# A change to a kernel

A Trainium2 kernel in raw Bass. Each change is traced through the code before it is run; then its result is given, and at the end why.

## The inputs

From the reference program:

~~~python
D_MODEL = 1024
BATCH = 1
SEQ = 512
DEPTH = 2
N_MEM = 256
HEAD_DIM = 64
ROPE_DIM = HEAD_DIM // 4
ROPE_THETA = 500000.0
RMS_EPS = 1e-6
N_TOK_HEADS = 12
N_MEM_HEADS = 4
MIX_WIDTH = (N_TOK_HEADS + N_MEM_HEADS) * HEAD_DIM
MEM_Q = N_MEM_HEADS * HEAD_DIM
D_FF = ((8 * D_MODEL // 3 + 255) // 256) * 256
Q_BLOCK = 128
DSA_KV_RANK = 128
DSA_NOPE = HEAD_DIM - ROPE_DIM
IDX_HEADS = 8
IDX_DIM = 64
DSA_TOPK_MAX = 256
DSA_COLS = [N_TOK_HEADS * HEAD_DIM, DSA_KV_RANK, ROPE_DIM,
            IDX_HEADS * IDX_DIM, IDX_DIM, IDX_HEADS, MEM_Q]
NSA_GROUPS = 2
NSA_HPG = N_TOK_HEADS // NSA_GROUPS
CMP_LEN = 32
CMP_STRIDE = 16
CMP_HIDDEN = 128
SLC_LEN = 64
SLC_TOP_MAX = 16
WIN = 512
NSA_Q_BLOCK = 64
FORCE_SCORE = 1e9
NSA_KV = NSA_GROUPS * HEAD_DIM
NSA_COLS = [N_TOK_HEADS * HEAD_DIM, NSA_KV, NSA_KV, NSA_KV, NSA_KV, NSA_KV, NSA_KV,
            N_TOK_HEADS * 3, MEM_Q]
N_A = (DEPTH + 1) // 2
N_B = DEPTH // 2
N_MIXERS = 2
N_GLA_LAYERS = (DEPTH + 1) // 2
def setup_inputs(seed=0):
    out = dict(first_inputs(seed))
    for name, value in second_inputs(seed + 1).items():
        if name != "x":
            out[name + "_2"] = value
    return out
def setup_inputs(seed=0):
    import zlib
    import numpy as np
    out = dict(_drawn_inputs(seed))
    spreads = {}
    factors = {'mem_norm': 8.0,
     'dsa_ckv_norm': 4.453,
     'nsa_cmp_pos_k': 64.0,
     'gla_b_gate_up_2': 8.0,
     'swa_sinks_2': 8.0,
     'ffn_norm': 3.913,
     'nsa_cmp_pos_v': 5.606,
     'nsa_cmp_k_w1': 4.038,
     'nsa_cmp_k_w2': 3.84}
    for name, (base, spread) in spreads.items():
        noise = np.random.default_rng([zlib.crc32(name.encode()), seed]).standard_normal(out[name].shape)
        drawn = base * np.exp(spread * noise) if base else spread * noise
        out[name] = __import__('jax').numpy.asarray(drawn.astype(out[name].dtype))
    for name, factor in factors.items():
        out[name] = (out[name] * factor).astype(out[name].dtype)
    return out
~~~

## The kernel

This version passes the check below. Parts that the changes do not touch are left out, as marked.

~~~python
from contextlib import ExitStack
import numpy as np
import concourse.bass as bass
from concourse import mybir
F32 = mybir.dt.float32
F32R = mybir.dt.float32r
BF16 = mybir.dt.bfloat16
I32 = mybir.dt.int32
ALU = mybir.AluOpType
ACT = mybir.ActivationFunctionType
AX = mybir.AxisListType
P = 128
SEQ, D, N_MEM, DEPTH = 512, 1024, 256, 2
KT = D // P
# ... lines 15 to 33 left out
GAINS = ["attn0", "attn1", "ffn0", "ffn1", "final", "mem0", "mem1", "mixpre0", "mixpre1", "mixpost0",
         "mixpost1", "mlppre0", "mlppre1", "mlppost0", "mlppost1", "swa_b_out", "swa_b_q"]
# ... lines 36 to 42 left out
SWA_TILES = ["sq0", "sq1", "sk0", "sk1", "sv"] + [f"sq{j}" for j in range(2, KT)]
AFTER_SV = "sq2"
def plan():
# ... lines 46 to 48 left out
    jobs += [(f"q0.{j}", 1) for j in range(6)]
    jobs += [(f"mk0.{j}", 1) for j in range(2)] + [("mv0", 2)]
    jobs += [(f"rope.q0.{j}", 0) for j in range(6)]
# ... lines 52 to 95 left out
JOB, CHUNK, SMALL = {}, {}, {}
_chunks = _small = 0
for _n, (_name, _c) in enumerate(JOBS):
    JOB[_name], CHUNK[_name], SMALL[_name] = _n, _chunks, _small
# ... lines 100 to 104 left out
GAINED = ["mlppre0", "mixpre1", "mlppre1"]
FOLLOWED = {"mixpost0": "mlppre0", "mlppost0": "mixpre1", "mixpost1": "mlppre1"}
ROOTED = ["final", "mlppost0", "mixpre1", "mlppost1"]
FIRST = {"attn0": "ckv", "mem0": "qidx3", "mem1": "widx", "ffn0": "up0.0", "attn1": "kc0", "ffn1": "up1.0", "mixpre0": "glr",
         "mlppre0": "mup00.0", "mixpre1": "sq0", "mlppre1": "mup10.0"}
SUMS = ["attn0", "mem", "ffn0", "attn1", "ffn1", "final", "mixpost0", "mlppre0", "mlppost0",
        "mixpre1", "mixpost1", "mlppre1", "mlppost1"]
SUMMED = ["mixpost0", "mlppost0", "mixpost1", "mlppost1"]
NORMS = ["attn0", "mem0", "mem1", "ffn0", "attn1", "ffn1", "mixpre0"]
UNITS = [("dsa", 48), ("mem0", 16), ("nsa0", 54), ("nsa1", 54), ("mem1", 16), ("swa0", 32), ("swa1", 32)]
UNIT0 = {n: sum(c for _, c in UNITS[:k]) for k, (n, _) in enumerate(UNITS)}
STAGED = {"dsa": 0, "mem0": 12, "nsa0": 16, "nsa1": 22, "mem1": 28, "swa0": 32, "swa1": 40}
PER_PAIR = {n: 18 if n.startswith("nsa") else 8 for n, _ in UNITS}
STREAMS = [[("dsa", 6, 0), ("mem0", 1, 0), ("mem0", 1, 1)],
           [("nsa0", 3, 0), ("nsa1", 3, 0), ("mem1", 1, 0), ("mem1", 1, 1)],
           [("swa0", 4, 0), ("swa1", 4, 0)]]
def attention_unit(kind, u):
    if kind.startswith("nsa"):
        hh, r = divmod(u, 9)
        return (hh, (r - 1) // 2, 1 + (r - 1) % 2) if r else (hh, 0, 0)
# ... lines 125 to 133 left out
def attention_stream(eng, passes, begin, pair_of_heads):
    for n, (kind, pairs, pair) in enumerate(passes):
        per = PER_PAIR[kind]
        follow = passes[n + 1] if n + 1 < len(passes) else None
        if n == 0:
            begin(lambda u: (kind, pair, u, 0))
        if pairs > 1:
            with eng.Fori(0, pairs - 1) as i:
                pair_of_heads(per, lambda u: (kind, pair, u, i) if u < per else (kind, pair, u - per, i + 1))
        def at(u):
            if u < per:
                return kind, pair, u, pairs - 1
            return (follow[0], follow[2], u - per, 0) if follow else None
        pair_of_heads(per, at)
# ... lines 148 to 155 left out
def program(nc, A):
    with ExitStack() as ctx:
# ... lines 158 to 165 left out
        sq = sb("sq", [P, 2, SEQ])
# ... lines 167 to 196 left out
        def norm_tile(k):
            return (tmp, sq)[k // 2 % 2][:, k % 2, :]
        relu_l, weighed, rope_t0 = sq, [diag, spare], tmp
        prob, probT = tmp, sq
# ... lines 201 to 208 left out
        with layer0, ExitStack() as s:
            q_dsa = sb("q_dsa", [P, TOK_HEADS, SEQ], F32R, s)
            k_dsa = [sb(f"k_dsa_{part}", [P, SEQ], F32R, s) for part in ("hi", "lo")]
# ... lines 212 to 214 left out
            with ExitStack() as s2:
                q0 = sb("q0", [P, 6, SEQ], where=s2)
# ... lines 217 to 230 left out
        with ExitStack() as s:
            q1 = sb("q1", [P, 6, SEQ], where=s)
            qmem1 = sb("qmem1", [P, 2, SEQ], where=s)
            k_nsa = [sb(f"k_nsa_{part}", [P, 4, SEQ], F32R, s) for part in ("hi", "lo")]
# ... lines 235 to 278 left out
        with ExitStack() as s:
            sq_q = sb("sq_q", [P, KT, SEQ], where=s)
            sk = sb("sk", [P, 2, SEQ], where=s)
            sv = sb("sv", [P, TT, P], where=s)
            k_swa = [sb(f"k_swa_{part}", [P, 2, SEQ], F32R, s) for part in ("hi", "lo")]
# ... lines 284 to 309 left out
        hi_ready, lo_ready = sem("hi_ready"), sem("lo_ready")
# ... lines 311 to 329 left out
        q_staged, pos0_staged = sem("q_staged"), sem("pos0_staged")
        q_rounded, q_split, k_rounded, k_split = sem("q_rounded"), sem("q_split"), sem("k_rounded"), sem("k_split")
# ... lines 332 to 352 left out
        def wait_product(eng, name, later=0):
            chunks = dict(JOBS)[name]
            if chunks:
                eng.wait_ge(chunks_used, CHUNK[name] + chunks + later)
# ... lines 357 to 360 left out
        ROPES = ["kidx"] + [f"qidx{j}" for j in range(4)] + ["dsa_k"] + [f"q0.{j}" for j in range(6)] + \
                [f"{s}{g}" for s in ("ks", "kw") for g in range(2)] + [f"q1.{j}" for j in range(6)]
        def rope_tile(name):
# ... lines 364 to 370 left out
            if name.startswith("q0."):
                t = q0[:, int(name[3]), :]
# ... lines 373 to 377 left out
        def output_of(kind):
            return {"dsa": o_tok0, "mem0": o_tok0, "nsa0": o_tok1, "nsa1": o_tok1, "mem1": o_tok1}.get(kind, o_tok2)
        def split_queries(kind):
            return {"dsa": (q_dsa, 0, 0), "nsa0": (q_nsa, 0, 6), "nsa1": (q_nsa, 6, 6), "swa0": (q_swa, 0, 12), "swa1": (q_swa, 8, 12)}[kind]
        def staged(kind):
            return {"d": q_stage0, "n": q_stage1, "s": q_stage2}[kind[0]]
        def both_heads(kind, j, tile):
            q = split_queries(kind)[0]
            for hh in range(2):
                rows, others = slice(HD * hh, HD * hh + HD), slice(HD - HD * hh, P - HD * hh)
                yield tile[rows, :], q[rows, 2 * j + hh, :], q[others, 2 * j + hh, :]
        block = ctx.enter_context(nc.Block())
        @block.sync
        def _(sp):
            def load(t, per=0, i=0):
                if per or t >= RAW:
                    sp.wait_ge(lo_ready, t - RAW + 1 + per * i)
# ... lines 395 to 411 left out
        def _(pool):
            def rest(t, per=0, i=0):
                pool.wait_ge(hi_ready, t + 1 + per * i)
                nc.gpsimd.tensor_tensor(w_lo[:, t % RING, :], w_raw[:, t % RAW, :],
                                        w_hi[:, t % RING, :].bitcast(F32), ALU.subtract).then_inc(lo_ready, 1)
            def rests(t, end):
                while t < end and t % RING:
                    rest(t)
                    t += 1
                loops = (end - t) // RING
                if loops:
                    with pool.Fori(0, loops) as i:
                        for u in range(RING):
                            rest(t + u, RING, i)
                for t in range(t + loops * RING, end):
                    rest(t)
            def stage(hh, kind, pair, u, i):
                rows = slice(HD * hh, HD * hh + HD)
                before = STAGED[kind] + 2 * pair + hh + 2 * i
                if not isinstance(before, int) or before:
                    pool.wait_ge(q_staged, before)
                if kind.startswith("mem"):
                    wait_evacuated(pool, f"q{kind}.{pair}")
                    src = (qmem0 if kind == "mem0" else qmem1)[rows, pair, :]
                    nc.gpsimd.tensor_copy(q_plain[rows, :], src).then_inc(q_staged, 1)
                    return
                if kind.startswith("nsa"):
                    src = q1[rows, bass.ds(i + 3 * int(kind[3]), 1), :].rearrange("p a n -> p (a n)")
                    nc.gpsimd.tensor_copy(q_pos0[rows, :], src).then_inc(pos0_staged, 1)
                    pool.wait_ge(pos0_staged, 6 * int(kind[3]) + hh + 1 + 2 * i)
                q, head, _ = split_queries(kind)
                if kind.startswith("swa"):
                    pool.wait_ge(q_split, 24 + head + hh + 1 + 2 * pair + 2 * i)
                src = q[:, bass.ds(head + hh + 2 * i, 1), :].rearrange("p a n -> p (a n)")
                nc.gpsimd.tensor_copy(staged(kind)[:, hh, :], src).then_inc(q_staged, 1)
            def attention_begin(at):
                for hh in range(2):
                    stage(hh, *at(0))
            def add_sink(kind, pair, u, i):
                head, four = heads_before(kind, u), slice(slot_of(kind, u), slot_of(kind, u) + TT)
                pool.wait_ge(sink_ready, head + 1 + 2 * i)
                nc.gpsimd.tensor_tensor(oscale[:, four], psum_p[:, four], sinkexp[:, four], ALU.add).then_inc(sum_ready, 1)
            def pair_of_heads(per, at):
                for hh in range(2):
                    half = range(hh * per // 2, (hh + 1) * per // 2)
                    if at(0)[0].startswith("swa"):
                        add_sink(*at(half[0]))
                    if at(per):
                        kind, pair, u, i = at(half[-1])
                        pool.wait_ge(scores_ready, UNIT0[kind] + pair * per + u + 1 + per * i)
                        stage(hh, *at(per))
            def add_normed(name):
                b = SUMMED.index(name)
                def rest_of_gained(k):
                    pool.wait_ge(gain_made, KT // 2 * GAINED.index(FOLLOWED[name]) + k // 2 + 1)
                    nc.gpsimd.tensor_tensor(h_lo[:, k, :], gained[:, k // 2, :], h_hi[:, k, :].bitcast(F32), ALU.subtract).then_inc(gain_split[1], 1)
                for k in range(1, KT, 2):
                    pool.wait_ge(m_scaled, KT * b + k + 1)
                    nc.gpsimd.tensor_tensor(x[:, k, :], x[:, k, :], tmp[:, k % 2, :], ALU.add).then_inc(x_added[1], 1)
                    if name in FOLLOWED and k >= 3:
                        rest_of_gained(k - 2)
                if name in FOLLOWED:
                    rest_of_gained(KT - 1)
            def rest_of_norm(name, hi, lo, n=SEQ):
                for k in range(1, KT, 2):
                    pool.wait_ge(h_rounded, KT * NORMS.index(name) + k + 1)
                    nc.gpsimd.tensor_tensor(lo[:, k, :], norm_tile(k)[:, 0:n], hi[:, k, :].bitcast(F32), ALU.subtract).then_inc(h_ready[1], 1)
            def norms(start, names):
                for name in names:
                    end = CHUNK[FIRST[name]] + AHEAD
                    rests(start, end)
                    start = end
                    if name in SUMS[1:] and SUMS[SUMS.index(name) - 1] in SUMMED:
                        add_normed(SUMS[SUMS.index(name) - 1])
                    if name in GAINED:
                        continue
                    if name.startswith("mem"):
                        rest_of_norm(name, mem_hi[int(name[3])], mem_lo[int(name[3])], N_MEM)
                    else:
                        rest_of_norm(name, h_hi, h_lo)
                return start
            def index_scores(qt):
                n = (qt + 1) * P
                tile = score[:, qt % 2, 0:n]
                if qt > 2:
                    pool.wait_ge(dsa_masked, qt - 1)
                nc.gpsimd.memset(tile[:, 0:qt * P], 0.0).then_inc(idx_chain, 1)
                nc.gpsimd.tensor_copy(tile[:, qt * P:n], masks[:, P:2 * P]).then_inc(idx_chain, 1)
                pool.wait_ge(idx_chain, 2 * qt)
                for h in range(IDX_HEADS):
                    c = (qt - 1) * IDX_HEADS + h
                    pool.wait_ge(idx_weighed, c + 1)
                    if h:
                        pool.wait_ge(idx_added, c)
                    nc.gpsimd.tensor_tensor(tile, tile, weighed[c % 2][:, 0:n], ALU.add).then_inc(idx_added, 1)
            start = norms(0, ["attn0", "mem0", "mem1"])
            for qt, after in ((1, "q0.0"), (2, "q0.3"), (3, "qmem0.0")):
                rests(start, CHUNK[after] + AHEAD)
                start = CHUNK[after] + AHEAD
# ... lines 511 to 532 stand in the diff
        @block.tensor
        def _(pe):
            def bank_free(n, per=0, i=0):
                if per or n >= 2:
                    pe.wait_ge(evacuated[n % 2], n // 2 + per // 2 * i)
            def chunk_ready(t, per=0, i=0):
                pe.wait_ge(lo_ready, t + 1 + per * i)
            def three(out, w, xs, first, last, swap=False):
                (wh, wl), (xh, xl) = w, xs
                for n, (a, b) in enumerate(((wh, xh), (wh, xl), (wl, xh))):
                    if swap:
                        a, b = b, a
                    r = nc.tensor.matmul(out, a, b, start=first and n == 0, stop=last and n == 2)
                return r
            def after_norm(out, t, xs, norm):
                for k in range(KT):
                    wh, wl = slot(t, k)
                    rounded(norm, k)
                    nc.tensor.matmul(out, wh, xs[0][:, k, :], start=k == 0, stop=False)
                    nc.tensor.matmul(out, wl, xs[0][:, k, :], start=False, stop=False)
                for k in range(KT):
                    normed(norm, k)
                    r = nc.tensor.matmul(out, slot(t, k)[0], xs[1][:, k, :], start=False, stop=k == KT - 1)
                return r
            def slot(t, k, width=P):
                return (w_hi[:, t % RING, k * P:k * P + width], w_lo[:, t % RING, k * P:k * P + width])
            def column_tile(name, hs=(h_hi, h_lo), n=SEQ, last=True, norm=None, cat=None):
                t = CHUNK[name]
                bank_free(JOB[name])
                chunk_ready(t)
                for k in range(0 if norm else KT):
                    if cat == "gla":
                        pe.wait_ge(go_split, k + 1)
                    elif cat:
                        wait_evacuated(pe, f"{cat}.{k}")
                    r = three(of(name)[:, 0:n], slot(t, k), (hs[0][:, k, :], hs[1][:, k, :]), k == 0, last and k == KT - 1)
                if norm:
                    r = after_norm(of(name)[:, 0:n], t, hs, norm)
                if last:
                    r.then_inc(chunks_used, 1)
            def token_tiles(name, chunks, tiles, hs=(h_hi, h_lo)):
                t = CHUNK[name]
                assert t % RING < RING - 1
                bank_free(JOB[name])
                chunk_ready(t + 1)
                for n, a in enumerate(tiles):
                    for k in range(KT):
                        w = [part[:, t % RING:t % RING + 2, k * P:(k + 1) * P] for part in (w_hi, w_lo)]
                        xs = (hs[0][:, k, a * P:(a + 1) * P], hs[1][:, k, a * P:(a + 1) * P])
                        out = of(name)[:, n * 2 * P:(n + 1) * 2 * P].rearrange("p (c n) -> p c n", c=2)
                        r = three(out, w, xs, k == 0, k == KT - 1, swap=True)
                r.then_inc(*((chunks_used, 2) if chunks else (small_done, 1)))
            def to_tokens(name, tile):
                job = f"{name}T"
                bank_free(JOB[job])
                wait_evacuated(pe, name)
                if name == "sv":
                    pe.wait_ge(swa_biased, SWA_TILES.index("sv") + 1)
                for a in range(TT):
                    r = nc.tensor.transpose(of(job)[:, a * P:(a + 1) * P], tile[:, a * P:(a + 1) * P], ident[:, :])
                r.then_inc(small_done, 1)
            def rounded(name, k):
                if name in GAINED:
                    pe.wait_ge(gain_rounded, KT * GAINED.index(name) + k + 1)
                    return
                pe.wait_ge(h_rounded, KT * NORMS.index(name) + k + 1)
            def normed(name, k):
                if name in GAINED:
                    pe.wait_ge(gain_split[k % 2], KT // 2 * GAINED.index(name) + k // 2 + 1)
                    return
                pe.wait_ge(h_ready[k % 2], KT // 2 * NORMS.index(name) + k // 2 + 1)
            def sum_of(job, sources, n=SEQ, inverse=True):
                bank_free(JOB[job])
                for a in range(n // P):
                    for c, src in enumerate(sources):
                        r = nc.tensor.matmul(of(job)[:, a:a + 1], src[:, a * P:(a + 1) * P], ones[:, 0:1],
                                             start=c == 0, stop=c == len(sources) - 1)
# ... lines 610 to 617 left out
            def sum_squares(name, n=SEQ):
                b = 9 * SUMS.index(name)
                pe.wait_ge(sq_added, b + 9)
                if name == "final":
                    pe.wait_ge(gained_sq_added, KT + 2)
                    bank_free(JOB["sum.final"])
                    for n, src in enumerate((sqacc, spare)):
# ... lines 625 to 644 left out
            def scores(kind, pair, u, i):
                hh, qt, br = attention_unit(kind, u)
                per, o, l = PER_PAIR[kind], HD * hh, int(kind[3]) if kind[3:] else 0
                g = UNIT0[kind] + pair * per + u
                out = score_bank[bank_of(kind, u)]
                if u % (per // 2) == 0:
                    pe.wait_ge(q_staged, STAGED[kind] + 2 * pair + hh + 1 + 2 * i)
# ... lines 652 to 665 left out
                q = staged(kind)[:, hh, qt * P:(qt + 1) * P]
                if kind == "dsa":
# ... lines 668 to 672 left out
                for part, k in enumerate(ks):
                    nc.tensor.matmul(out[:, 0:n], q, k, start=part == 0, stop=False)
# ... lines 675 to 685 left out
            def values(kind, pair, u, i):
                hh, qt, br = attention_unit(kind, u)
# ... lines 688 to 699 left out
                for n, kt in enumerate(kts):
                    if kind == "dsa":
                        v = dsa_v[:, kt, :]
                    elif kind.startswith("mem"):
                        v = v_mem[:, l, kt, (2 * pair + hh) * HD:(2 * pair + hh + 1) * HD]
# ... lines 705 to 710 left out
            def attention_begin(at):
                for u in range(4):
                    scores(*at(u))
                for u in range(2):
                    transposes(*at(u))
            def pair_of_heads(per, at):
                for u in range(per):
                    if at(u + 4):
                        scores(*at(u + 4))
                    if at(u + 2):
                        transposes(*at(u + 2))
                    values(*at(u))
# ... lines 723 to 731 left out
            def up(prefix, tiles, norm):
                n0, t0 = JOB[f"{prefix}.0"], CHUNK[f"{prefix}.0"]
# ... lines 734 to 744 left out
            def down(prefix, hi, lo, tiles, per_tile, step, before):
                n0, t0 = JOB[f"{prefix}.0"], CHUNK[f"{prefix}.0"]
                with pe.Fori(0, KT // step) as i:
                    for j in range(step):
                        bank_free(n0 + j, step, i)
                        for c in range(per_tile):
# ... lines 751 to 753 left out
                            for k in range(ks_):
# ... lines 755 to 757 left out
                                r = three(bank[(n0 + j) % 2][:, :], slot(t, k), (hi[:, f, :], lo[:, f, :]), f == 0, f == tiles - 1)
# ... lines 759 to 770 left out
            sum_of("ckvsum", [sq[:, 0, :]], inverse=False)
# ... lines 772 to 796 left out
            for j in range(3):
                column_tile(f"q0.{j}")
            index_scores(2)
            for j in range(3, 6):
                column_tile(f"q0.{j}")
            memory(0)
            index_scores(3)
            for j in range(6):
                rope(f"q0.{j}")
# ... lines 806 to 815 left out
            pe.wait_ge(q_split, 12)
            pe.wait_ge(k_split, 1)
            attention_stream(pe, STREAMS[0], attention_begin, pair_of_heads)
            for l in range(DEPTH):
                if l == 1:
# ... lines 821 to 823 left out
                    for c, name in enumerate(("cmp_hk", "cmp_hv")):
# ... lines 825 to 859 left out
                    pe.wait_ge(q_split, 24)
                    pe.wait_ge(k_split, 5)
                    attention_stream(pe, STREAMS[1], attention_begin, pair_of_heads)
# ... lines 863 to 920 left out
            def gla_sum(h):
                for j in range(2):
                    wait_evacuated(pe, f"go{h}.{j}")
                sum_of(f"gosum{h}", [sq[:, j, :] for j in range(2)], inverse=False)
# ... lines 925 to 936 left out
            for l in range(DEPTH):
                if l == 1:
# ... lines 939 to 952 left out
                    attention_stream(pe, STREAMS[2], attention_begin, pair_of_heads)
# ... lines 954 to 964 left out
        def _(act):
# ... lines 966 to 975 left out
            def product(name, c=None):
                n = dict(JOBS)[name]
                if n:
                    split_ahead(CHUNK[name] + n - 1)
                wait_product(act, name)
            def move(name, out, src=None, func=ACT.Copy, **how):
                product(name)
                nc.scalar.activation(out, of(name)[:, 0:SEQ] if src is None else src, func, **how).then_inc(evacuated[JOB[name] % 2], 1)
            def square(k, name, src, n=SEQ, ready=None, later=0):
# ... lines 985 to 987 left out
                nc.scalar.activation(sq[:, k % 2, 0:n], src, ACT.Square).then_inc(sq_done, 1)
# ... lines 989 to 999 left out
            def round_norm(name, hi, n=SEQ):
                for k in range(KT):
                    act.wait_ge(h_made, KT * NORMS.index(name) + k + 1)
                    nc.scalar.activation(hi[:, k, :], norm_tile(k)[:, 0:n], ACT.Copy).then_inc(h_rounded, 1)
# ... lines 1004 to 1027 left out
            def round_queries(kind, j, tile):
                for part, hi, _ in both_heads(kind, j, tile):
                    nc.scalar.activation(hi, part, ACT.Copy).then_inc(q_rounded, 1)
# ... lines 1031 to 1053 left out
            def attention_begin(at):
                for u in range(3):
                    exponentials(*at(u))
                for u in range(2):
                    if not moved_by_vector(at(u)[0], u):
                        move_transposed(*at(u))
            def pair_of_heads(per, at):
                for u in range(per):
                    if at(u + 3):
                        exponentials(*at(u + 3))
                    if at(u + 2) and not moved_by_vector(at(u + 2)[0], at(u + 2)[2]):
                        move_transposed(*at(u + 2))
# ... lines 1066 to 1079 left out
            def up_gated(l):
                n0, t0 = JOB[f"up{l}.0"], CHUNK[f"up{l}.0"]
                def body(i, ahead):
                    for f in range(2):
# ... lines 1084 to 1087 left out
                        nc.scalar.activation(sq[:, f, :], bank[b % 2][:, :], ACT.Silu).then_inc(evacuated[b % 2], 1)
# ... lines 1089 to 1092 left out
            def up_relu(l, half):
                t0, n0 = CHUNK[f"mup{l}{half}.0"], JOB[f"mup{l}{half}.0"]
                c0 = 2 * FT + HALF_FT * (2 * l + half)
                def body(i, ahead):
                    for f in range(4):
# ... lines 1098 to 1100 left out
                        nc.scalar.activation(sq[:, f % 2, :], bank[(n0 + f) % 2][:, :], ACT.Relu).then_inc(relu_done, 1)
# ... lines 1102 to 1104 left out
            def down(prefix, per_tile, step, name, src):
                t0, n0 = CHUNK[f"{prefix}.0"], JOB[f"{prefix}.0"]
                def body(i, ahead):
                    for j in range(step):
# ... lines 1109 to 1113 left out
                        nc.scalar.activation(sq[:, j % 2, :], tile, ACT.Square).then_inc(sq_done, 1)
# ... lines 1115 to 1121 left out
            for part in range(2):
                half = slice(part * KT // 2, (part + 1) * KT // 2)
                act.dma_start(x[:, half, :], A["xT"][:, half, :]).then_inc(x_in[part], 16)
# ... lines 1125 to 1137 left out
            nc.scalar.activation(sq[:, 0, :], of("ckv")[:, :], ACT.Square).then_inc(evacuated[JOB["ckv"] % 2], 1)
# ... lines 1139 to 1157 left out
            for j in range(3):
                move(f"q0.{j}", q0[:, j, :], scale=SCALE)
            index_logits(2)
            for j in range(3, 6):
                move(f"q0.{j}", q0[:, j, :], scale=SCALE)
            memory(0)
            index_logits(3)
            for j in range(6):
                act.wait_ge(roped, 7 + j)
                round_queries("dsa", j, q0[:, j, :])
# ... lines 1168 to 1170 left out
            attention_stream(act, STREAMS[0], attention_begin, pair_of_heads)
            for l in range(DEPTH):
                if l == 1:
# ... lines 1174 to 1181 left out
                    for name in ("kc0", "kc1", "vc0", "vc1"):
                        split_ahead(CHUNK[name])
# ... lines 1184 to 1215 left out
                    attention_stream(act, STREAMS[1], attention_begin, pair_of_heads)
                concat(f"cat{l}", l)
                for j in range(KT):
                    split_ahead(CHUNK[f"wo{l}.{j}"])
# ... lines 1220 to 1253 left out
            for stage, h in GLA_STAGES:
# ... lines 1255 to 1259 left out
                elif stage == "outputs":
                    for j in range(2):
# ... lines 1262 to 1266 left out
                        nc.scalar.activation(sq[:, j, :], of(name)[:, :], ACT.Square).then_inc(evacuated[JOB[name] % 2], 1)
# ... lines 1268 to 1274 left out
            for l in range(DEPTH):
                if l == 1:
                    split_ahead(CHUNK["sq0"])
                    act.wait_ge(late_sum, 1)
                    nc.scalar.activation(root[:, :], late_sum_bank[:, 0:TT], ACT.Sqrt, bias=eps[:, 0:1]).then_inc(root_ready, 1)
                    for n, name in enumerate(SWA_TILES):
                        split_ahead(CHUNK[name])
                        act.wait_ge(swa_biased, n + 1)
                        j = int(name[2:] or 0)
                        if name.startswith("sq"):
                            round_queries("swa0", j, sq_q[:, j, :])
# ... lines 1286 to 1289 left out
                    attention_stream(act, STREAMS[2], attention_begin, pair_of_heads)
                    concat("scat", 2)
                for j in range(KT):
                    split_ahead(CHUNK[f"mix{l}.{j}"])
# ... lines 1294 to 1311 left out
        def _(dve):
# ... lines 1313 to 1319 left out
            def add_square(k, name, n=SEQ, per=0, i=0):
# ... lines 1321 to 1323 left out
                nc.vector.tensor_tensor(sqacc[:, 0:n], sqacc[:, 0:n], sq[:, k % 2, 0:n], ALU.add).then_inc(sq_added, 1)
# ... lines 1325 to 1353 left out
            def norm(name, src, hi, lo, rstd, n=SEQ):
# ... lines 1355 to 1360 left out
                if b:
                    for part in range(2):
                        dve.wait_ge(h_ready[part], KT // 2 * b)
                whole(0)
                whole(1)
                for k in range(0, KT, 2):
# ... lines 1367 to 1369 left out
                    nc.vector.tensor_tensor(lo[:, k, :], norm_tile(k)[:, 0:n], hi[:, k, :].bitcast(F32), ALU.subtract).then_inc(h_ready[0], 1)
# ... lines 1371 to 1397 left out
            def rest_of_queries(kind, j, tile):
                dve.wait_ge(q_rounded, 2 * (split_queries(kind)[2] + j) + 2)
                for part, hi, lo in both_heads(kind, j, tile):
                    nc.vector.tensor_tensor(lo, part, hi.bitcast(F32), ALU.subtract).then_inc(q_split, 1)
            def rest_of_keys(n, raw, hi, lo):
                dve.wait_ge(k_rounded, n + 1)
                nc.vector.tensor_tensor(lo, raw, hi.bitcast(F32), ALU.subtract).then_inc(k_split, 1)
            def maximum(kind, pair, u, i):
# ... lines 1406 to 1419 left out
                if kind.startswith("swa"):
                    r0 = 24 + g - UNIT0["swa0"]
# ... lines 1422 to 1438 left out
            def output(kind, pair, u, i):
                hh, qt, br = attention_unit(kind, u)
# ... lines 1441 to 1444 left out
                if kind.startswith("mem"):
                    c = (TOK_HEADS + 2 * pair + hh) * HD
                    of_head = slice(c, c + HD)
                else:
                    of_head = bass.ds(((6 if nsa else 8) * group + hh) * HD + P * i, HD)
                gate, gate2 = (bass.ds((6 * group + hh) * 3 + br + 6 * i, n) for n in (1, 2))
# ... lines 1451 to 1464 left out
                if swa:
# ... lines 1466 to 1470 left out
                    if u % TT == TT - 1:
                        dve.wait_ge(rinv_ready, UNIT0["swa0"] - (UNIT0["mem1"] - UNIT0["nsa0"]) + head + 1 + 2 * i)
# ... lines 1473 to 1497 left out
            def attention_begin(at):
                for u in range(4):
                    maximum(*at(u))
                if moved_by_vector(at(1)[0], 1):
                    move_transposed(*at(1))
            def pair_of_heads(per, at):
                for u in range(per):
                    if at(u + 4):
                        maximum(*at(u + 4))
                    if at(u + 2) and moved_by_vector(at(u + 2)[0], at(u + 2)[2]):
                        move_transposed(*at(u + 2))
                    output(*at(u))
# ... lines 1510 to 1514 left out
            def up_gated(l):
                n0, t0 = JOB[f"up{l}.0"], CHUNK[f"up{l}.0"]
                with dve.Fori(0, FT // 2) as i:
                    for f in range(2):
# ... lines 1519 to 1522 left out
                        nc.vector.tensor_tensor(tmp[:, f, :], sq[:, f, :], bank[b % 2][:, :], ALU.mult).then_inc(act_made, 1)
# ... lines 1524 to 1529 left out
            def up_relu(l, half):
                n0, t0 = JOB[f"mup{l}{half}.0"], CHUNK[f"mup{l}{half}.0"]
                c0, r0 = 2 * FT + HALF_FT * (2 * l + half), HALF_FT * (2 * l + half)
                with dve.Fori(0, HALF_FT // 4) as i:
                    for f in range(4):
                        b = n0 + f
                        dve.wait_ge(relu_done, r0 + f + 1 + 4 * i)
                        nc.vector.tensor_tensor(tmp[:, f % 2, :], sq[:, f % 2, :], bank[b % 2][:, :], ALU.mult).then_inc(act_made, 1)
# ... lines 1538 to 1543 left out
            def down(prefix, per_tile, step_, name, dst, add):
                n0, t0 = JOB[f"{prefix}.0"], CHUNK[f"{prefix}.0"]
# ... lines 1546 to 1590 left out
            for l in range(DEPTH):
# ... lines 1592 to 1594 left out
                for part in range(2):
                    dve.wait_ge(h_ready[part], KT // 2 * (NORMS.index(f"mem{l}") + 1))
# ... lines 1597 to 1601 left out
            for j in range(6):
                rope(f"q0.{j}")
            index_top(3)
            dve.wait_ge(roped, 12)
            attention_stream(dve, STREAMS[0], attention_begin, pair_of_heads)
            for l in range(DEPTH):
                if l == 1:
# ... lines 1609 to 1615 left out
                    for c, s_ in enumerate("kv"):
# ... lines 1617 to 1634 left out
                    for j in range(6):
                        rope(f"q1.{j}")
                        if j:
                            rest_of_queries("nsa0", j - 1, q1r[:, (j - 1) % 2, :])
                    rest_of_queries("nsa0", 5, q1r[:, 5 % 2, :])
                    wait_evacuated(dve, "gatesT")
                    dve.wait_ge(roped, len(ROPES))
                    attention_stream(dve, STREAMS[1], attention_begin, pair_of_heads)
# ... lines 1643 to 1669 left out
                wait_evacuated(dve, name)
                dve.wait_ge(g_logged, h + 1)
                nc.vector.tensor_tensor(g_la[:, :], g_la[:, :], g_ab[:, :], ALU.subtract).then_inc(g_cummed, 1)
                dve.wait_ge(g_cummed, 2 * h + 1)
                nc.vector.tensor_tensor_scan(g_cum[:, :], g_reset[:, :], g_la[:, :], 0.0, ALU.mult, ALU.add).then_inc(g_cummed, 1)
                dve.wait_ge(g_cummed, 2 * h + 2)
                cum = g_cum[:, :].rearrange("p (n c) -> p n c", c=GLA_CHUNK)
                last = cum[:, :, GLA_CHUNK - 1:GLA_CHUNK].to_broadcast([P, N_CHUNK, GLA_CHUNK])
                nc.vector.tensor_tensor(g_end[:, :].rearrange("p (n c) -> p n c", c=GLA_CHUNK), last, cum, ALU.subtract).then_inc(g_diffed, 1)
                dve.wait_ge(g_exped, 3 * h + 2)
                wait_evacuated(dve, f"gq{h}")
                nc.vector.tensor_copy(decay[:, h, :], g_exp[:, :].rearrange("p (n c) -> p n c", c=GLA_CHUNK)[:, :, GLA_CHUNK - 1])
                nc.vector.scalar_tensor_tensor(gq[:, h, :], gq[:, h, :], float(P) ** -0.5, g_exp[:, :], ALU.mult, ALU.mult).then_inc(g_gated, 1)
                nc.vector.tensor_tensor(k_inv[:, h, :], gk[:, h, :], g_inv[:, :], ALU.mult).then_inc(g_gated, 1)
                dve.wait_ge(g_exped, 3 * h + 3)
                nc.vector.tensor_tensor(gk[:, h, :], gk[:, h, :], g_end[:, :], ALU.mult).then_inc(g_gated, 1)
            dve.wait_ge(g_gated, 12)
            dve.wait_ge(gla_in, 32)
            step(nc.vector.memset(attT[:, :, :, :], 0.0))
            def gla_scores(h):
                name = f"gatt{h}"
                wait_product(dve, name)
                nc.vector.copy_predicated(attT[:, h % 2, :, :], gla_mask[:, :].unsqueeze(1).to_broadcast([P, TT, P]),
                                          of(name)[:, :].rearrange("p (a n) -> p a n", a=TT)).then_inc(evacuated[JOB[name] % 2], 1)
                for n in range(N_CHUNK - 1):
                    if n < N_CHUNK - 2:
                        dve.wait_ge(gds_ready, (N_CHUNK - 2) * h + n + 1)
                    else:
                        wait_product(dve, f"gds{h}")
                    if n:
                        dve.wait_ge(state_made, (N_CHUNK - 2) * h + n)
                        ins = nc.vector.scalar_tensor_tensor(state[:, h % 2, n + 1, :], state[:, h % 2, n, :], decay[:, h, n:n + 1], state_bank(n),
                                                             ALU.mult, ALU.add)
                    else:
                        ins = nc.vector.tensor_copy(state[:, h % 2, 1, :], state_bank(n))
                    if n < N_CHUNK - 2:
                        ins.then_inc(state_made, 1)
                    else:
                        ins.then_inc(evacuated[JOB[f"gds{h}"] % 2], 1)
            def gla_norm(h):
                wait_product(dve, f"goinv{h}")
                rstd = of(f"goinv{h}")
                for j in range(2):
                    step(nc.vector.scalar_tensor_tensor(tmp[:, j, :], g_o[j][:, h, :], col(f"gla_n{j}"), rstd[:, :], ALU.mult, ALU.mult))
                    if j:
                        release(f"gosum{h}")
                    wait_evacuated(dve, f"gg{2 * h + j}")
                    nc.vector.tensor_tensor(gsilu[:, 2 * h + j, :], tmp[:, j, :], gsilu[:, 2 * h + j, :], ALU.mult).then_inc(go_made, 1)
            def gla_split(h):
                for j in range(2):
                    k = 2 * h + j
                    dve.wait_ge(go_rounded, k + 1)
                    nc.vector.tensor_tensor(h_lo[:, k, :], gsilu[:, k, :], h_hi[:, k, :].bitcast(F32), ALU.subtract).then_inc(go_split, 1)
            for stage, h in GLA_STAGES:
                if stage == "scores":
                    gla_scores(h)
                elif stage == "sum":
                    roots_on_diagonal(f"gosum{h}")
                elif stage == "norm":
                    gla_norm(h)
                elif stage == "split":
                    gla_split(h)
            for l in range(DEPTH):
                if l == 1:
                    zero_sum("mixpre1")
                    for k in range(KT):
                        add_square(k, "mixpre1")
                    dve.wait_ge(root_ready, ROOTED.index("mixpre1") + 1)
                    step(nc.vector.reciprocal(inv_root, root))
                    on_diagonal(inv_root)
                    dve.wait_ge(late_inverse, 1)
                    step(nc.vector.tensor_copy(spare[:, :], late_inverse_bank[:, :]))
                    def projected(name, n, out, bias, *scale):
                        wait_product(dve, name)
                        nc.vector.tensor_tensor(out, of(name)[:, :], spare[:, :], ALU.mult).then_inc(evacuated[JOB[name] % 2], 1)
                        wait_evacuated(dve, name)
                        nc.vector.tensor_scalar(out, out, bias, *(scale or [None]), *([ALU.add] + [ALU.mult] * len(scale))).then_inc(swa_biased, 1)
# ... lines 1747 to 1753 stand in the diff
                    for n, name in enumerate(SWA_TILES):
                        j = int(name[2:] or 0)
                        if name.startswith("sq"):
                            projected(name, n, sq_q[:, j, :], col("swa_b_q", j), SCALE)
                        elif name == "sv":
                            projected(name, n, diag[:, :], col("swa_bv"))
                        else:
                            projected(name, n, sk[:, j, :], col(f"swa_bk{j}"))
                        if n:
                            rest_of(SWA_TILES[n - 1])
                    rest_of(SWA_TILES[-1])
                    attention_stream(dve, STREAMS[2], attention_begin, pair_of_heads)
                    concat("scat", 2)
                zero_sum(f"mixpost{l}")
                for j in range(KT):
                    name = f"mix{l}.{j}"
                    wait_product(dve, name)
                    if l == 0:
                        ins = nc.vector.tensor_copy(m[:, j, :], of(name)[:, :])
                    else:
                        ins = nc.vector.tensor_scalar(m[:, j, :], of(name)[:, :], col("swa_b_out", j), None, ALU.add)
                    ins.then_inc(evacuated[JOB[name] % 2], 1)
                    add_square(j, f"mixpost{l}")
                def add_normed(name):
                    follow = FOLLOWED.get(name)
                    rstd = inverse(f"sum.{name}")
                    b = SUMMED.index(name)
                    def scaled(k):
                        if b or k >= 2:
                            dve.wait_ge(x_added[k % 2], KT // 2 * b + k // 2)
                        nc.vector.scalar_tensor_tensor(tmp[:, k % 2, :], m[:, k, :], col(name, k), rstd, ALU.mult, ALU.mult).then_inc(m_scaled, 1)
                    def rest_of_gained(k):
                        dve.wait_ge(gain_rounded, KT * GAINED.index(follow) + k + 1)
                        nc.vector.scalar_tensor_tensor(h_lo[:, k, :], x[:, k, :], col(follow, k), h_hi[:, k, :].bitcast(F32),
                                                       ALU.mult, ALU.subtract).then_inc(gain_split[0], 1)
                    scaled(0)
                    for k in range(0, KT, 2):
                        scaled(k + 1)
                        dve.wait_ge(m_scaled, KT * b + k + 1)
                        nc.vector.tensor_tensor(x[:, k, :], x[:, k, :], tmp[:, 0, :], ALU.add).then_inc(x_added[0], 1)
                        if k + 2 < KT:
                            scaled(k + 2)
                        if follow and k:
                            rest_of_gained(k - 2)
                    dve.wait_ge(m_scaled, KT * (b + 1))
                    release(f"sum.{name}")
                    if follow:
                        rest_of_gained(KT - 2)
                add_normed(f"mixpost{l}")
                for half in range(2):
                    up_relu(l, half)
                    if half:
                        wait_product(dve, f"sum.mlppre{l}")
                        nc.vector.tensor_scalar(mean_sq[:, :], of(f"sum.mlppre{l}")[:, 0:TT], EPS, None, ALU.add).then_inc(
                            evacuated[JOB[f"sum.mlppre{l}"] % 2], 1)
                        wait_evacuated(dve, f"sum.mlppre{l}")
                        step(nc.vector.scalar_tensor_tensor(eps_out[:, :], mean_sq[:, :], EPS, mean_sq[:, :], ALU.mult, ALU.mult))
                    down(f"mdown{l}{half}", 2, 2, f"mlppost{l}" if half else f"mlppre{l}", m, half == 1)
                add_normed(f"mlppost{l}")
def by_columns(w):
    k, n = w.shape
    pad = -n % P
    if pad:
        w = np.concatenate([w, np.zeros((k, pad), w.dtype)], 1)
    n = (n + pad) // P
    return w.reshape(k // P, P, n, P).transpose(2, 1, 0, 3).reshape(n, P, k)
def by_rows_of(w, per_tile):
    f, n = w.shape
    pad = per_tile * D - f
    if pad:
        w = np.concatenate([w, np.zeros((pad, n), w.dtype)], 0)
    return w.reshape(per_tile, KT, P, n // P, P).transpose(3, 0, 2, 1, 4).reshape(-1, P, D)
def interleave(a, b):
    return np.stack([a, b], 1).reshape(-1, *a.shape[1:])
def twice(w):
    return np.concatenate([w, w], 1)
def weight_stream(v):
# ... lines 1831 to 1878 left out
    same = (a[:, None] // GLA_CHUNK == a[None, :] // GLA_CHUNK) & (a[:, None] <= a[None, :])
# ... lines 1880 to 1921 left out
~~~

## The check

Each version is built for the chip and then run in the instruction-level simulator with its race detector on. The run must end, and the outputs must be finite and agree with the reference within bounds. A version can fail by a data race, a semaphore race, a deadlock, NaN or inf, wrong values, a read of memory that it has not written, or a refusal by the build. The simulator fills memory that was never written with NaN and refuses most reads of bytes that still belong to an earlier tile.

## Change 1, to the kernel above

~~~diff
--- before.py
+++ after.py
@@ -511,22 +511,36 @@
                 if qt == 1:
                     pool.wait_ge(consts_made, 2)
                 index_scores(qt)
-            for j in range(6):
-                pool.wait_ge(q_rounded, 2 * j + 2)
-                for hh, (part, hi, lo) in enumerate(both_heads("dsa", j, q0[:, j, :])):
-                    if j or hh:
-                        pool.wait_ge(q_split, 2 * j + hh)
+            def rest_of_queries(kind, j, tile):
+                n = 2 * (split_queries(kind)[2] + j)
+                pool.wait_ge(q_rounded, n + 2)
+                for hh, (part, hi, lo) in enumerate(both_heads(kind, j, tile)):
+                    if n + hh:
+                        pool.wait_ge(q_split, n + hh)
                     else:
                         pool.wait_ge(idx_added, 3 * IDX_HEADS)
                     nc.gpsimd.tensor_tensor(lo, part, hi.bitcast(F32), ALU.subtract).then_inc(q_split, 1)
+            for j in range(6):
+                rest_of_queries("dsa", j, q0[:, j, :])
             pool.wait_ge(q_split, 12)
             for passes, after, heads, names in ((STREAMS[0], "wo0.0", 12, ["ffn0", "attn1"]),
                                                 (STREAMS[1], "wo1.0", 24, ["ffn1", "mixpre0", "mlppre0", "mixpre1"]),
-                                                (STREAMS[2], "mix1.0", 26, ["mlppre1"])):
+                                                (STREAMS[2], "mix1.0", 40, ["mlppre1"])):
+                begin = attention_begin
+                if passes is STREAMS[2]:
+                    rests(start, CHUNK[after])
+                    start = CHUNK[after]
+                    attention_begin(lambda u: ("swa0", 0, u, 0))
+                    begin = lambda at: None
                 rests(start, CHUNK[after] + AHEAD)
                 start = CHUNK[after] + AHEAD
+                if passes is STREAMS[2]:
+                    pool.wait_ge(lo_ready, start)
+                    pool.wait_ge(q_staged, STAGED["swa0"] + 2)
+                    for j in range(KT - 2, KT):
+                        rest_of_queries("swa0", j, sq_q[:, j, :])
                 pool.wait_ge(q_split, heads)
-                attention_stream(pool, passes, attention_begin, pair_of_heads)
+                attention_stream(pool, passes, begin, pair_of_heads)
                 start = norms(start, names)
             rests(start, N_CHUNKS)
             add_normed("mlppost1")
@@ -1747,7 +1761,7 @@
                         dve.wait_ge(swa_biased, n + 1)
                     def rest_of(name):
                         j = int(name[2:] or 0)
-                        if name.startswith("sq"):
+                        if name.startswith("sq") and j < KT - 2:
                             rest_of_queries("swa0", j, sq_q[:, j, :])
                         elif name.startswith("sk"):
                             rest_of_keys(5 + j, sk[:, j, :], k_swa[0][:, j, :], k_swa[1][:, j, :])
~~~

### Trace

1. Hunks, in order.
- Pool, query code: the inline loop over `"dsa"` becomes `rest_of_queries(kind, j, tile)`, with counts from `n = 2 * (split_queries(kind)[2] + j)`. It touches q_rounded, q_split, idx_added and the low halves of the query tiles.
- Pool, stream table: the q_split count for STREAMS[2] goes from 26 to 40.
- Pool, STREAMS[2] only: `rests` is cut in two at CHUNK["mix1.0"]; `attention_begin` runs between the parts (q_stage2, q_staged); then waits on lo_ready and q_staged; then the low parts of sq6 and sq7 (sq_q, q_swa). The stream gets an empty `begin`.
- DVE, `rest_of`: skips sq6 and sq7.

2. Does the dsa path still count the same? `split_queries("dsa")` is (q_dsa, 0, 0), so n = 2j. For j=0 the wait is q_rounded 2; hh=0 takes the idx_added branch, hh=1 waits q_split 1. For j=3: q_rounded 8, q_split 6 and 7. For j=5: q_rounded 12, q_split 10 and 11, then q_split 12. These are the old numbers exactly.

3. Count of q_split. Pool adds 12 for dsa. DVE adds 12 for nsa through `rest_of_queries("nsa0", ...)`, reaching 24, which is the stream 1 constant. DVE now adds two each for sq0 to sq5: 24 to 36. Pool adds four: 36 to 40. The constant 40 equals the total.

4. Can two engines' increments meet one wait? Pool's first sq6 instruction has n = 2*(12+6) = 36, so it waits q_split 36, which only DVE's twelve swa increments can produce. The next waits 37, then 38 and 39 for sq7; each follows Pool's own previous increment. Stage waits of 25 and 26 are met by DVE alone. Every value has one author.

5. Data for sq6 and sq7. Pool waits q_rounded 38 and 40. ACT's increments are 12, 12 and then two per tile in SWA order; sq6 takes 37 and 38, sq7 39 and 40. ACT rounds after `act.wait_ge(swa_biased, n + 1)`, that is after DVE's completed `tensor_scalar` into sq_q[:, j, :]. So the chain DVE write, ACT write of hi, Pool read of both is closed by semaphores. The low write goes to the opposite 64 partitions of heads 12 to 15; ACT's hi goes to the other half. The operands are SBUF only, two inputs and one output, and the same shape of subtract already ran on Pool for dsa, so PSUM is not involved.

6. Does staging still wait on what it reads? `attention_begin(lambda u: ("swa0", 0, u, 0))` runs stage(0) and stage(1). `before` is 32 and 33; the earlier streams staged 12 + 4 + 12 + 4 = 32. The q_split waits are 24 + 0 + hh + 1 = 25 and 26, covering heads 0 and 1 from sq0. The copies raise q_staged to 34, and `STAGED["swa0"] + 2` is 34. Later, `stage` at per waits 34 and up, so numbering inside the stream is intact. The no-op `begin` prevents a second staging: `attention_stream` calls it once at n == 0.

7. Could the Pool order deadlock? `rests(start, CHUNK["mix1.0"])` needs hi_ready up to the sq7 chunk; ACT's SWA loop supplies it, with swa_biased among its waits. DVE's `projected` needs PE products, which need lo_ready, which Pool supplies before it blocks on q_split. After sq1's product DVE runs `rest_of("sq0")`, giving 25 and 26 with no Pool help. Then `rests` to CHUNK + AHEAD needs ACT's further splits, the same end bound as before. ACT's body of `split_ahead` is left out, but that bound was already met before the stream. `lo_ready` has one increment per chunk from 0, all Pool's, so it reaches `start`.

8. Could the first `rests` call run backwards? SWA_TILES has 11 names between sq0 and mix1.0, and the starting point is CHUNK["sq0"] + AHEAD. A negative range would need AHEAD above those chunks; AHEAD's value is left out. Three rings of splits ahead are not plausible against `t % RING`, though the line itself is unseen.

9. Same-engine hazards on Pool. The Trainium skill's GPSIMD page says consecutive Pool instructions are no barrier between its cores. The low parts are written on partitions other than those read, so a later stage copy of heads 12 to 15 could read stale bytes. `pool.wait_ge(q_split, heads)` with 40 stands before the stream, and completion of all four is counted there. The rests and staged copies ahead are also drained by the waits on lo_ready and q_staged.

10. Waits lost on DVE. Skipping two calls drops its waits on q_rounded 38 and 40. The remaining branches in `rest_of` are `sq`, then `elif name.startswith("sk")`; the seven diff lines end there, so sq6 and sq7 do nothing, with no stray else. Does DVE later overwrite sq_q or the hi parts while ACT or Pool still reads? DVE then enters the stream: `maximum`, then `output` into o_tok2. Its allocation is left out. At u % TT == TT - 1 it waits rinv_ready, and Pool's add_sink for that head comes only after q_split 40, so finished heads are held back.

11. PE may now start scores sooner, since q_staged 33 arrives before the AHEAD rests and before sq6 and sq7. It reads q_stage2 heads 0 and 1 only, after the count, and Pool restages a slot only after scores_ready. PE's own column tiles precede in its program. The bank waits at lines 652 to 665 and 939 to 952 are left out; the old code also let q_staged 33 arrive without ordering it after sq7's evacuation, because ACT's last split precedes its wait for swa_biased 11.

12. Names: sq_q, KT, split_queries and both_heads are visible in the Pool closure, and `passes is STREAMS[2]` holds by identity.

13. Weighing: no printed line breaks. The riskiest access is Pool's read of sq_q[:, 6:8] and its low write while staging has begun; `pool.wait_ge(q_rounded, n + 2)` and the q_split waits of 36 to 40 close it. The remaining risk is a hidden ordering that leaned on the later staging. A pass is forecast.

Verdict before the run: it passes the check (chance of passing: 84 in 100).

### Result

The version passed the check.

## Why change 1 passed

A near version failed with a data race:

~~~text
RaceCondition: Serialization hazard (Pool instruction with Q7 core 4 writing SBUF partitions 64-79 then Pool instruction with Q7 core 0 writing SBUF partitions 64-79): the earlier instruction is Pool instruction #443 and engine Pool is only synchronized with Pool instructions through #441 when the current instruction issues; two Q7 cores both reading, or both writing, the same 16 SBUF partitions at the same time can corrupt data and hang the Pool engine (seen on trn2 hardware). Make the Pool engine wait for the earlier instruction's completion before it issues the current one.
Earlier instruction:
[cut]
~~~

From that version to this one:

~~~diff
--- before.py
+++ after.py
@@ -526,5 +526,5 @@
             for passes, after, heads, names in ((STREAMS[0], "wo0.0", 12, ["ffn0", "attn1"]),
                                                 (STREAMS[1], "wo1.0", 24, ["ffn1", "mixpre0", "mlppre0", "mixpre1"]),
-                                                (STREAMS[2], "mix1.0", 26, ["mlppre1"])):
+                                                (STREAMS[2], "mix1.0", 40, ["mlppre1"])):
                 begin = attention_begin
                 if passes is STREAMS[2]:
@@ -536,4 +536,6 @@
                 start = CHUNK[after] + AHEAD
                 if passes is STREAMS[2]:
+                    pool.wait_ge(lo_ready, start)
+                    pool.wait_ge(q_staged, STAGED["swa0"] + 2)
                     for j in range(KT - 2, KT):
                         rest_of_queries("swa0", j, sq_q[:, j, :])
~~~

The easiest place to break is Pool's first sq6 subtract. For hh=0 its output `lo` is `q[others, ...]`, which starts at partition 64, so Q7 core 0 writes partitions 64-79. The Pool instructions before it, `rest` writing `w_lo[:, ...]` and the copies into `q_stage2`, start at partition 0, so core 4 writes 64-79.

The rule, stated by the message: two cores may not both read or both write the same 16 partitions at once, and Pool must wait for the earlier completion. The GPSIMD skill page adds that consecutive Pool instructions are no barrier between cores.

The near version lacked `pool.wait_ge(lo_ready, start)` and `pool.wait_ge(q_staged, STAGED["swa0"] + 2)`. Its message, core 4 then core 0, with Pool synchronized only through #441 when #443 was the earlier instruction, fits a full-width write followed by that hh=0 subtract. The likely pair is the last `rest` and sq6's first subtract; the cut message does not name it. The two added waits cover every earlier `rest` and both staged copies. Inside the four subtracts, q_split 37, 38 and 39 separate each from the last.

The 40 covers the exit: sq7's hh=1 subtract reads `part` from partition 64, while full-width stream work starts at 0. No run shows that exit failing by itself.

On a chip. No chip run of this version is shown, and a pass in the simulator leaves that open.

The trace in hindsight. The forecast was right. Step 9 decided it in part: it says the rests and staged copies "are also drained by the waits on lo_ready and q_staged", which is the protection the near run shows missing. It never saw that operands starting at 64 shift the cores, and step 13 named q_rounded and q_split as the closing lines.

Step 9's "a later stage copy of heads 12 to 15 could read stale bytes" is false: `stage` itself waits q_split 37 to 40 for those heads, so 40 serves the core overlap instead.

Step 8 guesses about AHEAD; steps 7, 10 and 11 lean on left-out lines. The pass settles those doubts for the simulator.

To carry over. When Pool work on operands starting at partition 64 is placed beside full-width Pool work, check for a completion wait on both sides, since the Q7 cores are counted from each operand's start and can overlap even on unrelated tiles.
